# Regrouping the per-pair PSUM products of the RWKV side tasks: FT and Q products issued together, build products batched, and one product tile moved to the other PSUM pool

A Trainium2 kernel in Tile, reviewed for correctness before it was run.

## The reference

~~~python
import jax, jax.numpy as jnp
from jax import lax
import numpy as np
D_MODEL = 2048
BATCH = 1
SEQ = 512
DEPTH = 1
HEAD_DIM = 64
ATT_WIDTH = 1024
RWKV_WIDTH = 1024
MIX_WIDTH = ATT_WIDTH + RWKV_WIDTH
N_ATT_HEADS = ATT_WIDTH // HEAD_DIM
N_RWKV_HEADS = RWKV_WIDTH // HEAD_DIM
DIL_PATTERNS = ((128, 1), (512, 4), (2048, 16))
ATT_BLOCK = 128
ROPE_THETA = 10000.0
DECAY_LORA = 64
AAA_LORA = 64
GATE_LORA = 160
NORM_EPS = 1e-5
LNX_EPS = 64e-5
SHIFT_WIDTH = 3 * RWKV_WIDTH + DECAY_LORA + AAA_LORA + GATE_LORA
IN_WIDTH = 4 * ATT_WIDTH + SHIFT_WIDTH + RWKV_WIDTH
kernel_name = 'hymba_rwkv7_dilated_attention_hybrid'
def rms_norm(x, g):
    xf = x.astype(jnp.float32)
    y = xf * lax.rsqrt(jnp.mean(xf * xf, axis=-1, keepdims=True) + NORM_EPS)
    return (y * g.astype(jnp.float32)).astype(x.dtype)
def apply_rope(t, pos):
    inv_freq = ROPE_THETA ** (-jnp.arange(0, HEAD_DIM, 2, dtype=jnp.float32) / HEAD_DIM)
    ang = pos.astype(jnp.float32)[:, None] * inv_freq[None, :]
    cos = jnp.cos(ang)[None, :, None, :]
    sin = jnp.sin(ang)[None, :, None, :]
    t = t.astype(jnp.float32)
    t1, t2 = t[..., : HEAD_DIM // 2], t[..., HEAD_DIM // 2:]
    return jnp.concatenate([t1 * cos - t2 * sin, t2 * cos + t1 * sin], axis=-1)
def dilated_window_attention(q, k, v, dilation, n_back):
    B, S, H, Dh = q.shape
    L = S // dilation
    nb = -(-L // ATT_BLOCK)
    Lp = nb * ATT_BLOCK
    def to_classes(t):
        t = t.reshape(B, L, dilation, H, Dh).transpose(0, 2, 3, 1, 4)
        return jnp.pad(t, ((0, 0), (0, 0), (0, 0), (0, Lp - L), (0, 0)))
    def windows(t):
        t = jnp.pad(t, ((0, 0), (0, 0), (0, 0), (ATT_BLOCK, 0), (0, 0)))
        t = t.reshape(B, dilation, H, nb + 1, ATT_BLOCK, Dh)
        return jnp.concatenate([t[:, :, :, :-1], t[:, :, :, 1:]], axis=4)
    qb = to_classes(q).reshape(B, dilation, H, nb, ATT_BLOCK, Dh)
    kw = windows(to_classes(k))
    vw = windows(to_classes(v))
    s = jnp.einsum('bdhnqc,bdhnkc->bdhnqk', qb, kw)
    qi = jnp.arange(ATT_BLOCK)[:, None]
    ki = jnp.arange(2 * ATT_BLOCK)[None, :]
    rel = ATT_BLOCK + qi - ki
    band = (rel >= 0) & (rel <= n_back)
    blk = jnp.arange(nb)[:, None, None]
    valid = band[None] & ((blk > 0) | (ki[None] >= ATT_BLOCK))
    s = jnp.where(valid, s, -jnp.inf)
    m = jnp.max(s, axis=-1, keepdims=True)
    p = jnp.exp(s - m)
    den = jnp.sum(p, axis=-1)
    o = jnp.einsum('bdhnqk,bdhnkc->bdhnqc', p, vw) / den[..., None]
    lse = m[..., 0] + jnp.log(den)
    o = o.reshape(B, dilation, H, Lp, Dh)[:, :, :, :L].transpose(0, 3, 1, 2, 4).reshape(B, S, H, Dh)
    lse = lse.reshape(B, dilation, H, Lp)[:, :, :, :L].transpose(0, 3, 1, 2).reshape(B, S, H)
    return o, lse
def dilated_mixture_attention(q, k, v, pos):
    B, S, _ = q.shape
    q = apply_rope(q.reshape(B, S, N_ATT_HEADS, HEAD_DIM), pos) * (HEAD_DIM ** -0.5)
    k = apply_rope(k.reshape(B, S, N_ATT_HEADS, HEAD_DIM), pos)
    v = v.reshape(B, S, N_ATT_HEADS, HEAD_DIM)
    outs, lses = [], []
    for window, dilation in DIL_PATTERNS:
        o, lse = dilated_window_attention(q, k, v, dilation, window // dilation)
        outs.append(o)
        lses.append(lse)
    wts = jax.nn.softmax(jnp.stack(lses), axis=0)
    o = jnp.einsum('pbsh,pbshc->bshc', wts, jnp.stack(outs))
    return o.reshape(B, S, ATT_WIDTH)
def rwkv7_recurrence(r, w, k, v, a, b):
    B, S, H, N = r.shape
    def step(state, inp):
        r_t, w_t, k_t, v_t, a_t, b_t = inp
        sa = jnp.einsum('bhij,bhj->bhi', state, a_t)
        state = (state * w_t[:, :, None, :] + sa[..., None] * b_t[:, :, None, :]
                 + v_t[..., None] * k_t[:, :, None, :])
        y = jnp.einsum('bhij,bhj->bhi', state, r_t)
        return state, y
    xs = tuple(t.transpose(1, 0, 2, 3) for t in (r, w, k, v, a, b))
    init = jnp.zeros((B, H, N, N), jnp.float32)
    _, y = lax.scan(step, init, xs)
    return y.transpose(1, 0, 2, 3)
def rwkv7_time_mix(u, z, mu, w0, w2, a0, a2, g2, k_k, k_a, r_k, lnx_g, lnx_b):
    B, S, _ = u.shape
    R = RWKV_WIDTH
    u_prev = jnp.pad(u, ((0, 0), (1, 0), (0, 0)))[:, :S]
    u = u + (u_prev - u) * mu
    r, k, v, wl, al, gl = jnp.split(
        u, [R, 2 * R, 3 * R, 3 * R + DECAY_LORA, 3 * R + DECAY_LORA + AAA_LORA], axis=-1)
    w_log = -jax.nn.softplus(-(w0 + jnp.matmul(jnp.tanh(wl), w2))) - 0.5
    decay = jnp.exp(-jnp.exp(w_log))
    a = jax.nn.sigmoid(a0 + jnp.matmul(al, a2))
    g = jnp.matmul(jax.nn.sigmoid(gl), g2)
    def heads(t):
        return t.reshape(B, S, N_RWKV_HEADS, HEAD_DIM)
    kk = heads(k * k_k)
    kk = kk / jnp.maximum(jnp.sqrt(jnp.sum(kk * kk, axis=-1, keepdims=True)), 1e-12)
    k = k * (1.0 + (a - 1.0) * k_a)
    rh, kh, vh, ah = heads(r), heads(k), heads(v), heads(a)
    y = rwkv7_recurrence(rh, heads(decay), kh, vh, -kk, kk * ah)
    mean = jnp.mean(y, axis=-1, keepdims=True)
    var = jnp.mean(jnp.square(y - mean), axis=-1, keepdims=True)
    y = ((y - mean) * lax.rsqrt(var + LNX_EPS)).reshape(B, S, R) * lnx_g + lnx_b
    bonus = (jnp.sum(rh * kh * r_k, axis=-1, keepdims=True) * vh).reshape(B, S, R)
    return (y + bonus) * g * jax.nn.silu(z)
def setup_inputs(seed: int = 0) -> dict:
    key = jax.random.key(seed)
    ks = jax.random.split(key, 16)
    f32 = jnp.float32
    R = RWKV_WIDTH
    x = jax.random.normal(ks[0], (BATCH, SEQ, D_MODEL), f32)
    norm_g = 1.0 + 0.02 * jax.random.normal(ks[1], (DEPTH, D_MODEL), f32)
    w_in = jax.random.normal(ks[2], (DEPTH, D_MODEL, IN_WIDTH), f32) * D_MODEL ** -0.5
    shift_mu = jax.random.uniform(ks[3], (DEPTH, SHIFT_WIDTH), f32)
    w0 = jnp.linspace(-6.0, -1.0, R, dtype=f32)[None, :] + 0.1 * jax.random.normal(ks[4], (DEPTH, R), f32)
    w2 = jax.random.normal(ks[5], (DEPTH, DECAY_LORA, R), f32) * (0.1 * DECAY_LORA ** -0.5)
    a0 = 0.1 * jax.random.normal(ks[6], (DEPTH, R), f32)
    a2 = jax.random.normal(ks[7], (DEPTH, AAA_LORA, R), f32) * (0.5 * AAA_LORA ** -0.5)
    g2 = jax.random.normal(ks[8], (DEPTH, GATE_LORA, R), f32) * GATE_LORA ** -0.5
    k_k = 0.85 + 0.02 * jax.random.normal(ks[9], (DEPTH, R), f32)
    k_a = 1.0 + 0.02 * jax.random.normal(ks[10], (DEPTH, R), f32)
    r_k = -0.04 + 0.05 * jax.random.normal(ks[11], (DEPTH, N_RWKV_HEADS, HEAD_DIM), f32)
    lnx_g = 1.0 + 0.02 * jax.random.normal(ks[12], (DEPTH, R), f32)
    lnx_b = 0.02 * jax.random.normal(ks[13], (DEPTH, R), f32)
    w_out = jax.random.normal(ks[14], (DEPTH, MIX_WIDTH, D_MODEL), f32) * MIX_WIDTH ** -0.5
    final_g = 1.0 + 0.02 * jax.random.normal(ks[15], (D_MODEL,), f32)
    return {'x': x, 'norm_g': norm_g, 'w_in': w_in, 'shift_mu': shift_mu, 'w0': w0,
            'w2': w2, 'a0': a0, 'a2': a2, 'g2': g2, 'k_k': k_k, 'k_a': k_a, 'r_k': r_k,
            'lnx_g': lnx_g, 'lnx_b': lnx_b, 'w_out': w_out, 'final_g': final_g}
def reference(x, norm_g, w_in, shift_mu, w0, w2, a0, a2, g2, k_k, k_a, r_k,
              lnx_g, lnx_b, w_out, final_g):
    B, S, _ = x.shape
    pos = jnp.arange(S, dtype=jnp.int32)
    A = ATT_WIDTH
    splits = [A, 2 * A, 3 * A, 4 * A, 4 * A + SHIFT_WIDTH]
    for l in range(DEPTH):
        h = rms_norm(x, norm_g[l])
        proj = jnp.matmul(h, w_in[l]).astype(jnp.float32)
        q, k, v, z_att, u_shift, z_rwkv = jnp.split(proj, splits, axis=-1)
        att = dilated_mixture_attention(q, k, v, pos) * jax.nn.silu(z_att)
        rwk = rwkv7_time_mix(u_shift, z_rwkv, shift_mu[l], w0[l], w2[l], a0[l], a2[l],
                             g2[l], k_k[l], k_a[l], r_k[l], lnx_g[l], lnx_b[l])
        mix = jnp.concatenate([att, rwk], axis=-1).astype(x.dtype)
        x = x + jnp.matmul(mix, w_out[l])
    return rms_norm(x, final_g)
_first_inputs = setup_inputs
def setup_inputs(seed=0):
    import zlib
    import numpy as np
    out = dict(_first_inputs(seed))
    spreads = {}
    factors = {'norm_g': 5.602,
     'w2': 64.0,
     'a0': 5.931,
     'k_k': 64.0,
     'k_a': 8.0,
     'lnx_g': 64.0,
     'lnx_b': 64.0,
     'final_g': 7.548}
    for name, (base, spread) in spreads.items():
        noise = np.random.default_rng([zlib.crc32(name.encode()), seed]).standard_normal(out[name].shape)
        drawn = base * np.exp(spread * noise) if base else spread * noise
        out[name] = __import__('jax').numpy.asarray(drawn.astype(out[name].dtype))
    for name, factor in factors.items():
        out[name] = (out[name] * factor).astype(out[name].dtype)
    return out
_narrow_inputs = setup_inputs
def setup_inputs(seed=0):
    out = dict(_narrow_inputs(seed))
    wider = {'k_k': 12.0, 'lnx_g': 8.54, 'lnx_b': 7.61, 'final_g': 3.09}
    for name, times in wider.items():
        mean = out[name].mean()
        out[name] = (mean + times * (out[name] - mean)).astype(out[name].dtype)
    return out
_drawn_inputs = setup_inputs
def setup_inputs(seed=0):
    import zlib
    import numpy as np
    out = dict(_drawn_inputs(seed))
    spreads = {}
    factors = {}
    for name, (base, spread) in spreads.items():
        noise = np.random.default_rng([zlib.crc32(name.encode()), seed]).standard_normal(out[name].shape)
        drawn = base * np.exp(spread * noise) if base else spread * noise
        out[name] = __import__('jax').numpy.asarray(drawn.astype(out[name].dtype))
    for name, factor in factors.items():
        out[name] = (out[name] * factor).astype(out[name].dtype)
    return out
~~~

## The kernel before

This version passed the check below.

Parts that the change does not touch are left out, as marked.

~~~python
import math
from contextlib import ExitStack
import numpy as np
import concourse.bass as bass
import concourse.tile as tile
from concourse import mybir
from concourse.masks import make_identity
from concourse._compat import with_exitstack
F32 = mybir.dt.float32
F32R = mybir.dt.float32r
I32 = mybir.dt.int32
AF = mybir.ActivationFunctionType
ALU = mybir.AluOpType
AX = mybir.AxisListType
PSUM = bass.MemoryType.PSUM
DRAM = bass.MemoryType.DRAM
P = 128
T = 512
D = 2048
KT = D // P
NP = 8
C = 64
NCH = T // C
KAPPA = math.exp(-0.5)
EPS = 1e-5
LNX_EPS = 64e-5
VB = 352
PV = {}
# ... lines 29 to 33 left out
NPV = _o
# ... lines 35 to 103 left out
def hymba_kernel(ctx: ExitStack, tc: tile.TileContext, xT, x, wa, wb, wo, pv, w2a2, g2, fg,
# ... lines 105 to 108 left out
    V = Engine(model, nc.vector, 0.07, 0.00104)
    S = Engine(model, nc.scalar, 0.06, 0.00095)
    G = Engine(model, nc.gpsimd, 0.15, 0.0020)
    TE = Tensor(model, nc.tensor)
    Q = Queue(model, nc.sync)
    hp = ctx.enter_context(tc.tile_pool(name="hp", bufs=1))
    cp = ctx.enter_context(tc.tile_pool(name="cp", bufs=1))
    wp = ctx.enter_context(tc.tile_pool(name="wp", bufs=3))
    kp = ctx.enter_context(tc.tile_pool(name="kp", bufs=1))
    sp = ctx.enter_context(tc.tile_pool(name="sp", bufs=4))
    pm = ctx.enter_context(tc.tile_pool(name="pm", bufs=4, space=PSUM))
    pp = ctx.enter_context(tc.tile_pool(name="pp", bufs=4, space=PSUM))
    dp = ctx.enter_context(tc.tile_pool(name="dp", bufs=1, space=DRAM))
    K1N, K2N, K4N, RAWN, AHEAD = 6, 20, 9, 2, 2
    def k2(shape, name, dt=F32):
        return kp.tile(shape, dt, tag="k2", bufs=K2N, name=name)
    def k1(shape, name, dt=F32):
        return kp.tile(shape, dt, tag="k1", bufs=K1N, name=name)
    def k4(shape, name, dt=F32):
        return kp.tile(shape, dt, tag="k4", bufs=K4N, name=name)
    def ps(name, shape=(P, 512)):
        return pp.tile(list(shape), F32, tag="ps", name=name)
    def small(shape, name, bufs=12, dt=F32):
        return sp.tile(shape, dt, tag=f"s{shape[1]}", bufs=4 if shape[1] == 4 else bufs, name=name)
    pvt = cp.tile([P, NPV], F32, name="pvt")
# ... lines 134 to 136 left out
    csts = cp.tile([P, 576], F32, name="csts")
    ident = csts[:, 0:128]
    qmask = csts[:, 128:192]
    fmask = csts[:, 192:320]
    gmask = [csts[:, 320:448], csts[:, 448:576]]
    bmt = cp.tile([P, 2 * P], F32, name="bmt")
    ones = k2([P, P], "ones")
    V.memset(ones, 1.0)
    bonesr = cp.tile([P, P], F32R, name="bonesr")
    hw0 = cp.tile([P, 16], F32, name="hw0")
    omu = cp.tile([P, 27], F32, name="omu")
    V.tensor_scalar(omu, pvt[:, 0:27], -1.0, 1.0, ALU.mult, ALU.add)
    warm = cp.tile([P, 1], F32, name="warm")
    S.activation(warm, ones[:, 0:1], AF.Tanh)
    hth, htl, normed = [], [], []
    rstd = cp.tile([P, T], F32, name="rstd")
    rtok = cp.tile([P, 4], F32, name="rtok")
    xt_b, xq_b, Lb = [], [], []
    def prologue():
# ... lines 156 to 173 left out
        for k in range(KT):
# ... lines 175 to 178 left out
            hh = hp.tile([P, T], F32R, tag=f"hh{k}", name=f"hh{k}")
            hl = hp.tile([P, T], F32R, tag=f"hl{k}", name=f"hl{k}")
# ... lines 181 to 198 left out
        for i in range(2):
            xq_b.append(dp.tile([NCH, P, 32], F32, name=f"xq{i}"))
            xt_b.append(cp.tile([P, NCH, C], F32, name=f"xtf{i}"))
            Lb.append(cp.tile([P, NCH, P], F32, name=f"L{i}"))
        start(later(), 23.7)
    def later():
# ... lines 205 to 210 left out
        for i in range(2):
            G.memset(xt_b[i], 0.0)
            G.tensor_copy(Lb[i][H[i], :, H[i]], ident[H[i], H[i]][:, None, :].to_broadcast([64, NCH, C]))
            yield 0.5, G
    def rms(acc):
        pr = ps("pr")
        for t in range(4):
            TE.matmul(pr[:, t:t + 1], acc[:, t * P:(t + 1) * P], ones[:, 0:1], start=True, stop=True)
        ms = small([P, 4], "ms")
        V.tensor_scalar(ms, pr[:, 0:4], 1.0 / D, EPS, ALU.mult, ALU.add)
# ... lines 221 to 225 left out
        yield 1.266, dg
        prb = ps("prb")
        TE.matmul(prb, ones, dg, start=True, stop=True)
        V.tensor_copy(rstd, prb)
        normed.append(True)
    chunks = []
    extra = {3}
    class Feeder:
# ... lines 234 to 236 left out
        def load(self, i=None, nparts=1):
# ... lines 238 to 249 left out
            raw = self.raw.get(i) if part else wp.tile([P, 1024], F32, tag="raw", bufs=RAWN, name=f"raw{i}_{name}")
# ... lines 251 to 255 left out
        def split(self, part, nparts=2, i=None):
# ... lines 257 to 261 left out
            if part == 0:
                if i in extra:
                    self.hl[i] = (k4([P, 1024], f"whi{i}", F32R), k4([P, 1024], f"wlo{i}", F32R))
                else:
                    self.hl[i] = (wp.tile([P, 1024], F32R, tag="whi", name=f"whi{i}"),
                                  wp.tile([P, 1024], F32R, tag="wlo", name=f"wlo{i}"))
# ... lines 268 to 325 left out
    CAP, SHARE, DEBT = 0.8, 1.4, 2.4
# ... lines 327 to 363 left out
    def run_main():
        for kind, name, fn in items:
            if kind == "c":
                fn()
            elif kind == "a":
                acc_ps = pm.tile([P, T], F32, tag="mm", name=f"mm_{name}")
# ... lines 370 to 381 left out
            elif kind == "aa":
                accs = [pm.tile([P, T], F32, tag="mm", name=f"mm_{nm}") for nm in name]
# ... lines 384 to 397 left out
            elif kind == "h":
                accs = [pm.tile([P, 256], F32, tag="mm", name=f"mh{t}") for t in range(4)]
# ... lines 400 to 412 left out
            elif kind == "t":
                hl = [feed.get() for _ in range(4)]
                for t in range(4):
                    tsl = slice(t * P, (t + 1) * P)
                    a = pp.tile([P, 256], F32, tag="ps", name=f"mt{t}")
# ... lines 418 to 424 left out
            else:
                n = VB if kind == "v" else 512
                while deferred and kind == "v":
                    deferred.pop(0)[1]()
                pool, tag = (pp, "ps") if kind == "o" and name % 2 else (pm, "mm")
                acc_ps = [pool.tile([P, 512], F32, tag=tag, name=f"m{kind}{name}{t}") for t in range(4)]
                hs_, ls_ = (hth, htl) if kind == "v" else (mh, ml)
                for kc in range(8):
                    hi, lo = feed.get()
                    for kk in range(2):
                        k = kc * 2 + kk
                        for t in range(4):
                            o = acc_ps[t][:, 0:n]
                            tsl = slice(t * P, (t + 1) * P)
                            TE.matmul(o, hs_[k][:, tsl], hi[:, kk, :], start=(k == 0), stop=False)
                            step()
                            TE.matmul(o, hs_[k][:, tsl], lo[:, kk, :], start=False, stop=False)
                            step()
                            TE.matmul(o, ls_[k][:, tsl], hi[:, kk, :], start=False, stop=(k == KT - 1))
                            feed.tick(kk * 4 + t)
                            step()
                after(2, lambda f=fn, a=acc_ps: f(a))
    def until(cond):
        while not cond():
            idle(0.2)
    def drain():
        while sides or deferred:
            step()
            idle(1.0)
    def shift_evac(src, mu, name, rows=P, scaled=True):
        u = k2([P, T + 1], f"u_{name}")
        G.memset(u[:rows, 0:1], 0.0)
        if scaled:
            V.tensor_tensor(u[:rows, 1:T + 1], src, rstd[:rows], ALU.mult)
        else:
            S.copy(u[:rows, 1:T + 1], src)
        d = k2([P, T], f"d_{name}")
        S.activation(d[:rows], u[:rows, 1:T + 1], AF.Copy, scale=omu[:rows, mu:mu + 1])
        V.scalar_tensor_tensor(d[:rows], u[:rows, 0:T], pvt[:rows, mu:mu + 1], d[:rows], ALU.mult, ALU.add)
        return d
    def flip_t(o, i, idn, row):
        if row == 0:
            TE.transpose(o, i, idn)
        else:
            TE.matmul(o, i, idn, start=True, stop=True)
    spill = {}
    def spill_out(key, t):
        d = dp.tile([P, T], F32, name=f"sp_{key}")
        Q.dma_start(d, t)
        spill[key] = d
    H = [slice(0, 64), slice(64, 128)]
    def evac(o, i, scale=None):
        if V.busy + 0.1 < S.busy:
            if scale is None:
                V.tensor_copy(o, i)
            else:
                V.tensor_scalar(o, i, scale, None, ALU.mult)
        elif scale is None:
            S.copy(o, i)
        else:
            S.activation(o, i, AF.Copy, scale=scale)
    state = {}
    scanned, solved, merged, built, half = set(), set(), set(), set(), {}
    def c3(t):
        return t.rearrange("p (c t) -> p c t", t=C)
    def hilo(src, name):
        hi = k2([P, T], f"h_{name}", F32R)
        lo = k2([P, T], f"l_{name}", F32R)
        S.activation(hi, src, AF.Copy)
        V.tensor_tensor(lo, src, hi.bitcast(F32), ALU.subtract)
        return hi, lo
    def blocks(dst, src, flip, name):
        z = k2([P, NCH, C], name)
        V.transpose(z.rearrange("p c t -> p (c t)"), src)
        yield 0.1, z
        for h in range(2):
            for i in range(2):
                for j in range(2):
                    if not flip and i == j:
                        continue
                    r = 64 * h + 32 * i
                    ro = 64 * (1 - h if flip else h) + 32 * j
                    evac(dst(h)[ro:ro + 32, :, 32 * i:32 * i + 32], z[r:r + 32, :, 32 * j:32 * j + 32])
                    yield 0.3
    wsp = {}
    def wprep(p):
        pc = slice(p * P, (p + 1) * P)
        wst = k1([P, 2, P], f"wst{p}")
        for h in range(2):
            Q.dma_start(wst[H[h]], w2a2[:, pc].rearrange("(j p) n -> p j n", j=2))
        yield 0.304, wst
        wsh = cp.tile([P, 2, P], F32R, tag="wsh", bufs=1, name=f"wsh{p}")
        wsl = cp.tile([P, 2, P], F32R, tag="wsl", bufs=1, name=f"wsl{p}")
        S.activation(wsh, wst, AF.Copy)
        yield 0.1, wsh
        V.tensor_tensor(wsl, wst, wsh.bitcast(F32), ALU.subtract)
        wsp[p] = (wsh, wsl)
    def pre(p, r, k, v):
        wsh, wsl = wsp.pop(p)
        kk = k2([P, T], f"kk{p}")
        S.activation(kk, k, AF.Copy, scale=col("k_k", p))
        sq = k2([P, T], f"sq{p}")
        S.activation(sq, kk, AF.Square)
        yield 0.0, sq
        zq = k2([P, T], f"zq{p}")
        V.transpose(zq, sq)
        rq, rt = (sp.tile([P, 32], F32, tag=n, bufs=1, name=f"{n}{p}") for n in ("rq", "rt"))
        G.memset(rq[:, 16:32], 0.0)
        V.tensor_reduce(rq[:, 0:16].rearrange("p (b c) -> p c b", b=2), zq.rearrange("p (c b s) -> p c b s", b=2, s=32), AX.X, ALU.add)
        V.transpose(rt, rq)
        yield 0.0, rt
        ssd = dp.tile([2, NCH, 2, 2, 32], F32, name=f"ssd{p}")
        for h in range(2):
            for i in range(2):
                for b in range(2):
                    r0 = 64 * h + 32 * i + 8 * b
                    Q.dma_start(ssd[i, :, h, b], rt[r0:r0 + 8])
        ssb = sp.tile([P, 2, 32], F32, tag="ssb", bufs=2, name=f"ssb{p}")
        for g in range(4):
            Q.dma_start(ssb[32 * g:32 * g + 32], ssd.rearrange("i c h b t -> (c h b) i t"))
        yield 0.0
        pw = ps(f"pw{p}")
        TE.matmul(pw, wsh[:, 0, :], tws[0], start=True, stop=False)
        TE.matmul(pw, wsl[:, 0, :], tws[0], start=False, stop=True)
        sw = k2([P, T], f"sw{p}")
        S.activation(sw, pw, AF.Tanh, bias=hw0[:, p:p + 1], scale=0.5)
        S.activation(sw, sw, AF.Copy, scale=0.5, bias=0.5)
        yield 1.0
        pa = ps(f"pa{p}")
        TE.matmul(pa, wsh[:, 1, :], tws[1], start=True, stop=False)
        TE.matmul(pa, wsl[:, 1, :], tws[1], start=False, stop=True)
        a = k2([P, T], f"a{p}")
        S.activation(a, pa, AF.Tanh, bias=hw0[:, 8 + p:9 + p], scale=0.5)
        S.activation(a, a, AF.Copy, scale=0.5, bias=0.5)
        cum = k2([P, T], f"cum{p}")
        for j in range(2):
            V.tensor_tensor_scan(cum[:, j * 256:j * 256 + 256], bmt, sw[:, j * 256:j * 256 + 256], 0.0, ALU.mult, ALU.add)
        yield 0.2, cum
        W = k2([P, NCH, C + 1], f"W{p}")
        G.memset(W[:, :, 0:1], 1.0)
        S.activation(W[:, :, 1:C + 1], c3(cum), AF.Exp, scale=-KAPPA)
        wi = k2([P, NCH, C], f"wi{p}")
        S.activation(wi, c3(cum), AF.Exp, scale=KAPPA)
        yield 0.1, W
        bt = k2([P, T], f"bt{p}")
        V.tensor_tensor(bt, kk, a, ALU.mult)
        Fa = k2([P, NCH, C], f"Fa{p}")
        V.scalar_tensor_tensor(Fa, c3(kk), -1.0, W[:, :, 0:C], ALU.mult, ALU.mult)
        V.tensor_tensor(c3(bt), c3(bt), wi, ALU.mult)
        wc = small([P, NCH], f"wc{p}")
        V.tensor_copy(wc[:, :, None], W[:, :, C:C + 1])
        yield 0.1, bt
        pM = ps(f"pM{p}", (P, NCH, C))
        for c in range(NCH):
            for h in range(2):
                TE.matmul(pM[H[h], c, :], bt[H[h], c * C:(c + 1) * C], Fa[H[h], c, :], start=True, stop=True)
        mc = k1([P, NCH, 32], f"mc{p}")
        mo = k1([P, NCH, 32], f"mo{p}")
        for h in range(2):
            r0 = 64 * h
            evac(mc[r0:r0 + 32], pM[r0:r0 + 32, :, 0:32])
            evac(mc[r0 + 32:r0 + 64], pM[r0 + 32:r0 + 64, :, 32:64])
        for h in range(2):
            r0 = 64 * h
            evac(mo[r0:r0 + 32], pM[r0:r0 + 32, :, 32:64])
        yield 0.1, mc
        md = dp.tile([NCH, P, 32], F32, name=f"md{p}")
        Q.dma_start(md.rearrange("c p t -> p c t"), mc)
        while p >= 1 and p - 1 not in solved:
            yield 0.5
        Mp = k4([P, 32, 32], f"Mp{p}")
        for g in range(4):
            Q.dma_start(Mp[32 * g:32 * g + 32], md.rearrange("c (q s) t -> (c q) s t", s=32))
        half[p] = mo
        rn2 = sp.tile([P, 32], F32, tag="rn2", bufs=2, name=f"rn2_{p}")
        V.tensor_tensor(rn2, ssb[:, 0, :], ssb[:, 1, :], ALU.add)
        V.tensor_scalar(rn2, rn2, 1e-24, None, ALU.max)
        V.reciprocal(rn2, rn2)
        start(subst(p, Mp, rn2), 0.06, Mp, rn2, rank=-1)
        V.tensor_scalar(a, a, -1.0, col("k_a", p), ALU.add, ALU.mult)
        V.scalar_tensor_tensor(k, a, 1.0, k, ALU.add, ALU.mult)
        rk = k2([P, T], f"rk{p}")
        V.scalar_tensor_tensor(rk, r, col("r_k", p), k, ALU.mult, ALU.mult)
        yield 0.1, rk
        rh, rl = hilo(rk, f"rk{p}")
        yield 0.1, rl
        pb = ps(f"pb{p}")
        TE.matmul(pb, bonesr, rh, start=True, stop=False)
        TE.matmul(pb, bonesr, rl, start=False, stop=True)
        bn = k2([P, T], f"bn{p}")
        V.tensor_tensor(bn, pb, v, ALU.mult)
        yield 0.1, bn
        spill_out(f"bn{p}", bn)
        while p >= 1 and p - 1 not in built:
            yield 0.5
        L = Lb
        X = [k4([P, NCH, P], f"X{h}_{p}") for h in range(2)]
        for h in range(2):
            S.copy(X[h][H[h], :, H[h]], ident[H[h], H[h]][:, None, :].to_broadcast([64, NCH, C]))
            V.tensor_tensor(L[h][H[h], :, H[1 - h]], c3(k)[H[h]], wi[H[h]], ALU.mult)
            G.tensor_tensor(X[h][H[h], :, H[1 - h]], c3(r)[H[h]], W[H[h], :, 1:C + 1], ALU.mult)
        yield 0.1, L[0], L[1]
        FT = k4([P, NCH, P], f"FT{p}")
        for q in range(2):
            pF = ps(f"pF{p}{q}", (P, 4, P))
            for c4 in range(4):
                c = 4 * q + c4
                for h in range(2):
                    TE.matmul(pF[H[h], c4, :], Fa[H[h], c, :], L[h][H[h], c, :], start=True, stop=True)
            V.tensor_tensor(FT[:, 4 * q:4 * q + 4, :], pF, fmask[:, None, :].to_broadcast([P, 4, P]), ALU.mult)
            yield 0.3
        yield 0.1, X[0], X[1]
        pQ = ps(f"pQ{p}", (P, NCH, C))
        for c in range(NCH):
            for h in range(2):
                TE.matmul(pQ[H[1 - h], c, :], bt[H[h], c * C:(c + 1) * C], X[h][H[h], c, H[1 - h]], start=True, stop=True)
        for h in range(2):
            o = H[1 - h]
            V.tensor_tensor(X[h][o, :, H[1 - h]], pQ[o], qmask[o, None, :].to_broadcast([64, NCH, C]), ALU.mult)
        yield 0.2
        yield from blocks(lambda h: X[h][:, :, H[h]], bt, True, f"zb{p}")
        A = [k2([P, NCH, C], f"A{h}_{p}") for h in range(2)]
        yield from blocks(lambda h: A[h], v, True, f"zv{p}")
        for h in range(2):
            G.memset(A[h][H[h], 0, :], 0.0)
        state[p] = dict(X=X, L=L, FT=FT, A=A, xt=xt_b[p % 2], wc=wc)
        yield 0.5
    def subst(p, Mp, rn2):
        while p >= 1 and p - 1 not in solved:
            yield 0.287
        V.tensor_tensor(Mp, Mp, rn2[:, None, :].to_broadcast([P, 32, 32]), ALU.mult)
        XT = sp.tile([P, 8, 32], F32, tag="XT", bufs=1, name=f"XT{p}")
        tmp = sp.tile([P, 8, 32], F32, tag="Xtmp", bufs=1, name=f"Xtmp{p}")
        G.memset(XT, 0.0)
        for g in range(4):
            V.tensor_copy(XT.rearrange("p c t -> p (c t)")[32 * g:32 * g + 32, 8 * g:8 * g + 232:33],
                          rn2[32 * g:32 * g + 32, 8 * g:8 * g + 8])
        yield 0.1, XT
        for j in range(31):
            n = 31 - j
            G.tensor_tensor(tmp[:, :, j + 1:32], XT[:, :, j:j + 1].to_broadcast([P, 8, n]),
                            Mp[:, j, j + 1:32][:, None, :].to_broadcast([P, 8, n]), ALU.mult)
            G.tensor_tensor(XT[:, :, j + 1:32], XT[:, :, j + 1:32], tmp[:, :, j + 1:32], ALU.add)
            yield -1.5, G
        solved.add(p)
        xq = xq_b[p % 2]
        for g in range(4):
            Q.dma_start(xq.rearrange("c (q g s) t -> g (c q) s t", q=4, g=4)[g], XT[32 * g:32 * g + 32])
        start(merges(p), rank=0)
        start(build(p), rank=0)
        start(scan(p), rank=0)
    def merges(p):
        while p >= 2 and p - 2 not in scanned:
            yield 2.16
        mo, xt, xqv = half.pop(p), xt_b[p % 2], xq_b[p % 2].rearrange("c p t -> p c t")
        xd = k1([P, NCH, 32], f"xd{p}")
        Q.dma_start(xd, xqv)
        for r in range(0, P, 32):
            Q.dma_start(xt[r:r + 32, :, r % 64:r % 64 + 32], xqv[r:r + 32])
        yield 0.531, xd
        def merge(lhs, xs, tag, blocks):
            xn = k1([P, NCH, 32], f"xn{tag}{p}")
            V.transpose(xn.rearrange("p c t -> p (c t)"), xs.rearrange("p c t -> p (c t)"))
            yield 0.1, xn
            zp = ps(f"zp{tag}{p}", (P, 2, NCH, 32))
            for c in range(NCH):
                for r0, r1 in blocks:
                    TE.matmul(zp[r1:r1 + 32, 0, c, :], lhs(r0, c), xn[r0:r0 + 32, c, :], start=True, stop=True)
            zs = k1([P, NCH, 32], f"zs{tag}{p}")
            S.copy(zs[32:64], zp[32:64, 0])
            V.tensor_copy(zs[96:128], zp[96:128, 0])
            yield 0.08, zs
            for c in range(NCH):
                for r0, r1 in blocks:
                    TE.matmul(zp[r0:r0 + 32, 1, c, :], zs[r1:r1 + 32, c, :], xs[r1:r1 + 32, c, :],
                              start=True, stop=True)
            return zp
        zp = yield from merge(lambda r0, c: mo[r0:r0 + 32, c, :], xd, "b", [(0, 32), (64, 96)])
        S.copy(xt[0:32, :, 32:64], zp[0:32, 1])
        V.tensor_copy(xt[64:96, :, 32:64], zp[64:96, 1])
        yield 0.345, xt
        merged.add(p)
    def build(p):
        while p not in state or p not in merged:
            yield 0.5
        st = state[p]
        X, L, FT, xt = (st[n] for n in ("X", "L", "FT", "xt"))
        for q in range(2):
            z = ps(f"zf{p}{q}", (P, 4, P))
            for c4 in range(4):
                for h in range(2):
                    TE.matmul(z[H[1 - h], c4, :], xt[H[h], 4 * q + c4, :], FT[H[h], 4 * q + c4, :], start=True, stop=True)
            for h in range(2):
                evac(L[h][H[1 - h], 4 * q:4 * q + 4, :], z[H[1 - h]])
            yield 0.3
        for q in range(2):
            for h in range(2):
                gp = ps(f"gp{p}{q}{h}", (P, 4, P))
                for c4 in range(4):
                    TE.matmul(gp[:, c4, :], L[h][:, 4 * q + c4, :], X[h][:, 4 * q + c4, :], start=True, stop=True)
                V.tensor_tensor(X[h][:, 4 * q:4 * q + 4, :], gp, gmask[h][:, None, :].to_broadcast([P, 4, P]), ALU.mult)
                yield 0.3
        built.add(p)
    def scan(p):
        while p not in built or (p >= 1 and p - 1 not in scanned):
            yield 0.5
        st = state.pop(p)
        GG, A, wc = (st[n] for n in ("X", "A", "wc"))
        yc = k2([P, NCH, C], f"yc{p}")
        for c in range(NCH):
            if c % 4 == 0:
                Y = ps(f"Y{p}{c}", (P, 2, 4, C))
            for h in range(2):
                TE.matmul(Y[:, h, c % 4, :], GG[h][:, c, :], A[h][:, c, :], start=True, stop=True)
            if c < NCH - 1:
                for h in range(2):
                    evac(A[h][H[h], c + 1, :], Y[H[h], h, c % 4, :], wc[H[h], c:c + 1])
                yield 0.1, A[0], A[1]
            if c % 4 == 3:
                for h in range(2):
                    evac(yc[H[h], c - 3:c + 1, :], Y[H[1 - h], h])
        scanned.add(p)
        bn = k2([P, T], f"bnl{p}")
        Q.dma_start(bn, spill[f"bn{p}"])
        yield 0.1, yc
        mean = small([P, NCH], f"mean{p}")
        V.tensor_reduce(mean, yc, AX.X, ALU.add)
        V.tensor_scalar(mean, mean, -1.0 / 64, None, ALU.mult)
        V.tensor_tensor(yc, yc, mean[:, :, None].to_broadcast([P, NCH, C]), ALU.add)
        ysq = k2([P, NCH, C], f"ysq{p}")
        S.activation(ysq, yc, AF.Square)
        yield 1.308, ysq
        var = small([P, NCH], f"var{p}")
        V.tensor_reduce(var, ysq, AX.X, ALU.add)
        V.tensor_scalar(var, var, 1.0 / 64, LNX_EPS, ALU.mult, ALU.add)
        yield 2.175, var
        rs = yield from rsqrt(var, f"gn{p}")
        V.tensor_tensor(yc, yc, rs[:, :, None].to_broadcast([P, NCH, C]), ALU.mult)
        yield 0.348, yc
        yt_ = k2([P, NCH, C], f"yt{p}")
        V.transpose(yt_.rearrange("p c t -> p (c t)"), yc.rearrange("p c t -> p (c t)"))
        yield from blocks(lambda h: yt_, yc.rearrange("p c t -> p (c t)"), False, f"zy{p}")
        yield 0.0, yt_
        yb = k2([P, T], f"yb{p}")
        S.activation(yb, yt_.rearrange("p c t -> p (c t)"), AF.Identity, bias=col("lnx_b", p), scale=col("lnx_g", p))
        G.tensor_tensor(yb, yb, bn, ALU.add)
        yield 2.6, yb
        spill_out(f"y{p}", yb)
    def rsqrt(vv, name):
        n = vv.shape[1]
        t = small([P, n], f"rt_{name}")
        y = small([P, n], f"ry_{name}")
        V.tensor_scalar(t.bitcast(I32), vv.bitcast(I32), 1, None, ALU.logical_shift_right)
        V.tensor_scalar(y.bitcast(I32), t.bitcast(I32), -1.0, float(0x5F3759DF), ALU.mult, ALU.add)
        for _ in range(3):
            V.scalar_tensor_tensor(t, y, -0.5, y, ALU.mult, ALU.mult)
            V.tensor_tensor(t, t, vv, ALU.mult)
            V.scalar_tensor_tensor(y, t, 1.5, y, ALU.add, ALU.mult)
            yield 0.0, y
        return y
    rp, am = [], []
    def att_consts():
        for i in range(2):
            c_ = Lb[0].rearrange("p c t -> p (c t)")[:, i * T:(i + 1) * T]
            Q.dma_start(c_, rope[i])
            G.tensor_tensor(c_, c_, rstd, ALU.mult)
            rp.append(c_)
        for i, (o_, n_) in enumerate(((0, 384), (384, 384), (768, 512))):
            m_ = (Lb[1].rearrange("p c t -> p (c t)")[:, 0:T], Lb[1].rearrange("p c t -> p (c t)")[:, T:2 * T], xt_b[0].rearrange("p c t -> p (c t)"))[i]
            Q.dma_start(m_[:, 0:n_], amask[:, o_:o_ + n_])
            am.append(m_)
    def att_mask(t):
        return (am[0][:, 0:128], am[0][:, 128:384], am[1][:, 0:384], am[2])[t]
    vt = []
    glt = {}
    def v_alloc():
        for t in range(4):
            vt.append(k4([P, 1024], f"vt{t}"))
    def v_evac(b, acc_ps):
        n = VB if b < 2 else VB - 32
        for t in range(4):
            dst = vt[t][:, b * VB:b * VB + n]
            if t % 2:
                S.activation(dst, acc_ps[t][:, 0:n], AF.Copy, scale=rtok[:, t:t + 1])
            else:
                V.tensor_scalar(dst, acc_ps[t][:, 0:n], rtok[:, t:t + 1], None, ALU.mult)
        if b == 2:
            gtok = k1([P, 4, 32], "gtok")
            for t in range(4):
                S.activation(gtok[:, t, :], acc_ps[t][:, n:VB], AF.Copy, scale=rtok[:, t:t + 1])
            start(gl32(gtok), 1.023)
    def sig(dst, src):
        S.activation(dst, src, AF.Tanh, scale=0.5)
        V.tensor_scalar(dst, dst, 0.5, 0.5, ALU.mult, ALU.add)
    def gl32(gtok):
        pg = ps("pg32")
        for t in range(4):
            TE.transpose(pg[0:32, t * P:(t + 1) * P], gtok[:, t, :], ident)
        d = shift_evac(pg[0:32], PV["mu_gl"] + 1, "gl32", rows=32, scaled=False)
        sig(d[0:32], d[0:32])
        yield 0.16, d
        dup = k2([P, T], "dup32")
        for q in range(4):
            Q.dma_start(dup[32 * q:32 * q + 32], d[0:32])
        yield 0.36, dup
        g = k2([P, T], "g32s", F32R)
        stack(g, dup, (slice(32, 64), slice(96, 128)))
        glt[2] = g
    rots = {}
    def rope_evac(g, i, p_):
        j, half = divmod(i, 2)
        m = rots.setdefault((g, j), {})
        if half == 0:
            for n, rr in ((0, 0), (3, 1)):
                m[n] = k2([P, T], f"m{n}_{g}{j}")
                V.tensor_tensor(m[n], p_, rp[rr], ALU.mult)
        else:
            for n, rr in ((1, 1), (2, 0)):
                m[n] = k2([P, T], f"m{n}_{g}{j}")
                V.tensor_tensor(m[n], p_, rp[rr], ALU.mult)
            G.tensor_tensor(m[0], m[0], m[1], ALU.subtract)
            G.tensor_tensor(m[2], m[2], m[3], ALU.add)
            start(assemble(g, j, (m[0], m[2])), 0.1, m[0], m[2])
    pairs = {}
    def assemble(g, j, rot):
        raws = []
        for pr_ in range(2):
            for h in range(2):
                raw_ = k2([P, T], f"{'qk'[j]}a_{g}{pr_}{h}")
                for d in range(2):
                    for i in range(2):
                        s0 = 32 * (2 * pr_ + h)
                        d0 = 64 * d + 32 * i
                        Q.dma_start(raw_[d0:d0 + 32, :], rot[i][s0:s0 + 32, :])
                raws.append(raw_)
            yield 5.1
        yield 0.225, *raws
        for pr_ in range(2):
            tl_ = pairs.setdefault(2 * g + pr_, {})
            if j == 0:
                q_ = k4([P, 2, T], f"q_{g}{pr_}", F32R)
                for h in range(2):
                    raw_ = raws[2 * pr_ + h]
                    S.activation(q_[:, h, :], raw_, AF.Copy)
                    r = H[1 - h]
                    V.tensor_tensor(q_[r, h, :], raw_[r], q_[r, h, :].bitcast(F32), ALU.subtract)
                tl_["q"] = q_
            else:
                for h in range(2):
                    raw_ = raws[2 * pr_ + h]
                    kd = k2([P, T], f"kd_{g}{pr_}{h}", F32R)
                    klo = k2([P, T], f"kl_{g}{pr_}{h}", F32R)
                    S.activation(kd, raw_, AF.Copy)
                    V.tensor_tensor(klo, raw_, kd.bitcast(F32), ALU.subtract)
                    tl_["k", h] = kd
                    tl_["kl", h] = klo
            yield 2.874
        if j == 1:
            start(att(g))
    def two(pa, t):
        o = 256 if t == 3 else 0
        return pa[:, o:o + 768].rearrange("p (j c) -> p j c", j=2)[:, :, t * P - o:t * P - o + P]
    def att(g):
        units = [(2 * g + pr_, t) for pr_ in range(2) for t in range(4)]
        po, ssb_, pts = {}, {}, {}
        for u in range(len(units) + 2):
            if u < len(units):
                pair, t = units[u]
                tl_ = pairs[pair]
                n = max(256, 128 * (t + 1))
                nv = 128 * (t + 1)
                tsl = slice(t * P, (t + 1) * P)
                for h in range(2):
                    sc = ps(f"s{pair}{h}{t}")
                    TE.matmul(sc[:, 0:n], tl_["q"][:, h, tsl], tl_["k", h][:, 0:n], start=True, stop=False)
                    TE.matmul(sc[:, 0:n], tl_["q"][:, h, tsl], tl_["kl", h][:, 0:n], start=False, stop=True)
                    ss = k2([P, T], f"ss{pair}{h}{t}")
                    nm = small([P, 1], f"nm{pair}{h}{t}")
                    V.tensor_tensor_reduce(ss[:, 0:nv], sc[:, 0:nv], att_mask(t), -0.125, 3.0e38,
                                           ALU.add, ALU.min, accum_out=nm)
                    den = small([P, 1], f"den{pair}{h}{t}")
                    S.activation(ss[:, 0:nv], ss[:, 0:nv], AF.Exp, bias=nm, scale=-1.0, accum_out=den)
                    ssb_[u, h] = (ss, den)
            if u >= 2:
                pair, t = units[u - 2]
                if t == 3:
                    po[pair] = pm.tile([P, T], F32, tag="mm", name=f"po{pair}")
                    for j in range(4):
                        for h in range(2):
                            hd = (2 * pair + h) * 64
# ... lines 915 to 928 left out
            if 1 <= u <= len(units):
                pair, t = units[u - 1]
                for h in range(2):
# ... lines 932 to 934 left out
                    pa, pb = pts[pair, h]
                    pt = ps(f"pt{pair}{h}{t}")
                    for j in range(t + 1):
                        TE.transpose(pt[:, j * P:(j + 1) * P], ss[:, j * P:(j + 1) * P], ident)
# ... lines 939 to 953 left out
    def gl128_evac(p_):
        d = shift_evac(p_, PV["mu_gl"], "gl128")
        sig(d, d)
        glt[0] = cp.tile([P, T], F32R, tag="ph", bufs=2, name="g128h")
        glt[1] = cp.tile([P, T], F32R, tag="ph", bufs=2, name="g128l")
# ... lines 959 to 967 left out
    def gate_g(p):
# ... lines 969 to 973 left out
        gh = cp.tile([P, 2, P], F32R, tag="wsh", bufs=1, name=f"gh{p}")
        gl = cp.tile([P, 2, P], F32R, tag="wsl", bufs=1, name=f"gl{p}")
# ... lines 976 to 981 left out
        yield 1.611, gl
        pg = ps(f"pg{p}")
        TE.matmul(pg, gh[:, 0, :], glt[0], start=True, stop=False)
        TE.matmul(pg, gh[:, 0, :], glt[1], start=False, stop=False)
        TE.matmul(pg, gl[:, 0, :], glt[0], start=False, stop=False)
        TE.matmul(pg, gl[:, 1, :], glt[2], start=False, stop=True)
        V.tensor_tensor(yl[8 + p], yl[8 + p], pg, ALU.mult)
        gated.add(8 + p)
# ... lines 990 to 1004 left out
    KO = list(range(8, 16)) + list(range(8))
    mh, ml = [], []
    def mix_split():
        for i, f in enumerate(KO):
            while mix[f] is None:
                yield 4.614
            h_ = hp.tile([P, T], F32R, tag=f"hh{i}", name=f"mh{f}")
            l_ = hp.tile([P, T], F32R, tag=f"hl{i}", name=f"ml{f}")
# ... lines 1013 to 1018 left out
    ssq = cp.tile([P, 4, 5], F32, name="ssq")
# ... lines 1020 to 1066 left out
    def lora_stack(t_):
# ... lines 1068 to 1072 left out
        for j in range(2):
            tw = cp.tile([P, T], F32R, tag="ph", bufs=2, name=f"tws{j}")
# ... lines 1075 to 1082 left out
    NZ, EARLY = 7, {2: 1, 3: 1, 4: 1, 5: 1, 6: 1}
# ... lines 1084 to 1124 left out
    def pre_out():
        drain()
        for nb in range(4):
            f_ = k2([P, 512], f"fg{nb}")
            Q.dma_start(f_, fg[nb * 512:(nb + 1) * 512][None, :].to_broadcast([P, 512]))
            fgt.append(f_)
        residual(0)
# ... lines 1132 to 1135 left out
    add_half(3, 0, half_evac, False)
    add_half(3, 1, last_evac, True)
    prologue()
    run_main()
    drain()
def _consts():
# ... lines 1142 to 1156 left out
    rope = np.stack([np.tile(np.cos(ang).T, (4, 1)), np.tile(np.sin(ang).T, (4, 1))]).astype(np.float32)
# ... lines 1158 to 1169 left out
def _layout(inp):
    f = {k: np.asarray(v) for k, v in inp.items()}
    A = 1024
# ... lines 1173 to 1222 left out
def kernel(**inputs):
# ... lines 1224 to 1228 left out
    for name, a in arrs.items():
        arrays[f"in_{name}_dram"] = a
        args.append(nc.dram_tensor(f"in_{name}_dram", a.shape, mybir.dt.from_np(a.dtype), kind="ExternalInput").ap())
    args.append(nc.dram_tensor("out_0_dram", (T, D), F32, kind="ExternalOutput").ap())
# ... lines 1233 to 1237 left out
~~~

## The change

The change makes the tensor engine work in longer bursts inside `pre` and `build`. In `pre`, both halves of the `FT` product and the whole `pQ` product are issued back to back, and the masked evacuations follow. `pQ` now comes from the `mm` pool, so the three banks needed at once do not all come from the four `ps` slots. In `build`, both `zf` products are issued before their four evacuations, which removes yields between short matmul groups.

~~~diff
--- before.py
+++ after.py
@@ -622,23 +622,20 @@
         for h in range(2):
             S.copy(X[h][H[h], :, H[h]], ident[H[h], H[h]][:, None, :].to_broadcast([64, NCH, C]))
             V.tensor_tensor(L[h][H[h], :, H[1 - h]], c3(k)[H[h]], wi[H[h]], ALU.mult)
             G.tensor_tensor(X[h][H[h], :, H[1 - h]], c3(r)[H[h]], W[H[h], :, 1:C + 1], ALU.mult)
-        yield 0.1, L[0], L[1]
+        yield 0.1, L[0], L[1], X[0], X[1]
         FT = k4([P, NCH, P], f"FT{p}")
-        for q in range(2):
-            pF = ps(f"pF{p}{q}", (P, 4, P))
-            for c4 in range(4):
-                c = 4 * q + c4
-                for h in range(2):
-                    TE.matmul(pF[H[h], c4, :], Fa[H[h], c, :], L[h][H[h], c, :], start=True, stop=True)
-            V.tensor_tensor(FT[:, 4 * q:4 * q + 4, :], pF, fmask[:, None, :].to_broadcast([P, 4, P]), ALU.mult)
-            yield 0.3
-        yield 0.1, X[0], X[1]
-        pQ = ps(f"pQ{p}", (P, NCH, C))
+        pF = [ps(f"pF{p}{q}", (P, 4, P)) for q in range(2)]
+        pQ = pm.tile([P, NCH, C], F32, tag="mm", name=f"pQ{p}")
+        for c in range(NCH):
+            for h in range(2):
+                TE.matmul(pF[c // 4][H[h], c % 4, :], Fa[H[h], c, :], L[h][H[h], c, :], start=True, stop=True)
         for c in range(NCH):
             for h in range(2):
                 TE.matmul(pQ[H[1 - h], c, :], bt[H[h], c * C:(c + 1) * C], X[h][H[h], c, H[1 - h]], start=True, stop=True)
+        for q in range(2):
+            V.tensor_tensor(FT[:, 4 * q:4 * q + 4, :], pF[q], fmask[:, None, :].to_broadcast([P, 4, P]), ALU.mult)
         for h in range(2):
             o = H[1 - h]
             V.tensor_tensor(X[h][o, :, H[1 - h]], pQ[o], qmask[o, None, :].to_broadcast([64, NCH, C]), ALU.mult)
         yield 0.2
@@ -708,16 +705,16 @@
         while p not in state or p not in merged:
             yield 0.5
         st = state[p]
         X, L, FT, xt = (st[n] for n in ("X", "L", "FT", "xt"))
+        z = [ps(f"zf{p}{q}", (P, 4, P)) for q in range(2)]
+        for c in range(NCH):
+            for h in range(2):
+                TE.matmul(z[c // 4][H[1 - h], c % 4, :], xt[H[h], c, :], FT[H[h], c, :], start=True, stop=True)
         for q in range(2):
-            z = ps(f"zf{p}{q}", (P, 4, P))
-            for c4 in range(4):
-                for h in range(2):
-                    TE.matmul(z[H[1 - h], c4, :], xt[H[h], 4 * q + c4, :], FT[H[h], 4 * q + c4, :], start=True, stop=True)
             for h in range(2):
-                evac(L[h][H[1 - h], 4 * q:4 * q + 4, :], z[H[1 - h]])
-            yield 0.3
+                evac(L[h][H[1 - h], 4 * q:4 * q + 4, :], z[q][H[1 - h]])
+        yield 0.3
         for q in range(2):
             for h in range(2):
                 gp = ps(f"gp{p}{q}{h}", (P, 4, P))
                 for c4 in range(4):
~~~

## The check

The check is the build for the chip, then a run in the instruction-level simulator with its race detector on. The run must end, and the outputs must be finite and agree with the reference within bounds. The ways it can end:

A. it passes
B. a data race: two accesses to the same memory (SBUF, PSUM or DRAM) that nothing orders, a PSUM bank conflict among them
C. a semaphore race: a wait that different increments can meet, or an increment or clear that is not ordered with a wait and can change what the wait sees
D. deadlock or hang: instructions wait on each other for ever, whether the build finds the cycle, the simulator stops, or the run times out
E. NaN or inf turns up in an output or on the way
F. wrong values: finite, but they differ from the reference by more than the check allows
G. a read of memory that was never written or still holds another tile's data, or an access out of bounds
H. the build refuses the kernel: no space, an operand or instruction that the hardware rules do not allow, or a check of the builder such as low-precision accumulation
I. the chip stops the program with an error

## The review, before the run

**Capacity and shapes.** `pm` and `pp` hold four one-bank slots each, which is all eight banks. `pQ` as `[P, NCH, C]` F32 is 8·64·4 = 2048 bytes, one bank, the same as an `mm` accumulator. Each `pF[q]` and `z[q]` is 4·128·4 = 2048 bytes. No pool grows.

**Indexing.** `pF[c // 4][H[h], c % 4, :]` with `Fa[H[h], c, :]` covers the same (q, c4) pairs as `c = 4 * q + c4`. The same holds for `z[c // 4]` with `xt[H[h], c, :]` and `FT[H[h], c, :]`. All 16 blocks are written before any mask or evacuation reads them.

**Written bits.** Every changed matmul has `start=True, stop=True`. The Trainium skill's PSUM page says such a start clears bits over bank × quadrants but leaves the data. Nothing accumulates across columns here, so interleaving the groups is harmless. The two `h` halves fall in different quadrants, as before.

**Races.** `pF[0]`, `pF[1]` and `pQ` are separate tiles in separate banks. Vector reads come later in trace order and get tracked dependencies. In `build`, `evac` may split the two halves of a bank between V and S. Those are different quadrants, and the old code did the same.

**L, X and xt reuse.** `pre(p)` writes `Lb` only after `p - 1 not in built` clears. `built.add(p)` still follows the last `gp`. `FT` is complete before `state[p]` is set, and `build` waits for that. The `X[h][o, :, H[1 - h]]` half is written only after the `pQ` matmuls have read the raw half `X[h][H[h], c, H[1 - h]]`. Those are different partitions.

**The `ps` slots.** `pre` now holds two until `FT` has its k4 slot. A generous k4 count at that point is X(p-2) 2, X(p-1) 2, FT(p-1) 1, Mp(p) 1, X(p) 2 and FT(p) 1. That is 9, against `K4N` = 9. `FT` therefore does not have to wait for `scan(p-1)`, which needs `ps` for `Y`. `build`'s two `z` tiles drain into `L`, which is permanently allocated, so they hold on to nothing.

**The `mm` slots: least trusted.** `pQ` now joins the first-write order of the main accumulators.
- During "a" items, about two accumulators are open: the current one and one whose evacuation is deferred. `pQ` is the third of four. Its inputs `bt` and `X` are traced earlier, and by the count above X(p) has k4 room, so later accumulators queued behind it do not feed it.
- During a "v" block all four slots are held, and `pQ(7)` may be traced in the middle. It then waits for `v_evac`.
- The remaining "v" matmuls need only `hth`/`htl` and weights from `wp`, none of which depends on `pQ`. Other ready PE work can pass the blocked `pQ`.
- `v_evac` needs `vt` from k4 and, for `b == 2`, `gtok` from k1. The k4 first writes ahead of `vt` are X(7) and FT(7), and neither needs `pQ`. `mo` and the merge tiles in k1 drain through `merges`, which does not read `pQ` either.
- `gp(7)` does depend on `pQ` and can block later `ps` first writes, but neither the "v" stream nor `v_evac` uses `ps`. The cost is a stall, with no cycle found.
- `rope_evac` reads `rp`, which sits in `Lb[0]`, so those projections belong after the last build. `po`, also in `mm`, already shows a side task using this pool.

The left-out item list and "aa" groups prevent a complete proof. A four-accumulator group whose evacuation needs k2 tiles queued behind `yc(p)` would be dangerous; nothing shown does this while `pre` runs.

**Yields and Python.** `yield 0.1, L[0], L[1], X[0], X[1]` passes the same tile objects as the two former yields. The list comprehensions close over `p` correctly.

**Numerics.** Products, masks and precision are unchanged.

Chances: A 0.80, B 0.03, C 0.01, D 0.10, E 0.01, F 0.02, G 0.01, H 0.02, I 0.00.

Forecast: A

## The result

The version deadlocked.

~~~text
DeadlockException: Deadlock detected!
Tile raw77_v1_6061 (needed by I-6062, InstDMACopy from kernel.py::102) is waiting for a slot of tag 'raw' of pool 'wp' (bufs=2); all of that tag's slots are held by raw75_v1_5884, raw76_v1_5961.
Tile pQ7_6008 (needed by I-6025, InstMatmult from kernel.py::93) is waiting for a slot of tag 'mm' of pool 'pm' (bufs=4); all of that tag's slots are held by mv00_5561, mv01_5562, mv02_5563, mv03_5564.
If the tiles on a line above must be live at the same time, raise bufs= for their tag or give some of them another tag.
  line 1230, in kernel: with tile.TileContext(nc) as tc:
~~~

## Why

**The fault.** The lines at fault are in `pre`: `pQ = pm.tile([P, NCH, C], F32, tag="mm", name=f"pQ{p}")`, followed by the matmuls into it. In the version that passed, `pQ` came from `ps(...)`. It now competes with the main stream's accumulators for the four `mm` slots.

The holders are `mv00` to `mv03`. The name `f"m{kind}{name}{t}"` with kind "v", block 0 and t from 0 to 3 gives exactly these. The "v" branch creates all four at once, so one block fills the whole tag.

**Code order.** The holders are numbered 5561 to 5564, the waiter `pQ7` 6008, so the holders come first. After tile 6008 come 16 `pF` matmuls (8 values of `c` times 2 of `h`), 6009 to 6024. I-6025 is therefore the first `pQ` matmul, at `c` = 0 and `h` = 0.

Side tasks such as `pre(7)` are advanced by the `step()` calls between the main stream's matmuls. The block is evacuated only later, through `after(2, lambda f=fn, a=acc_ps: f(a))` or the flush at the next "v" block. If every use of `mv00` to `mv03` stood before I-6025 in the code, and none of them waited for work behind it, nothing about `pQ7` could hold those slots. So some use stands after it: remaining matmuls of the block, `v_evac`, or both.

**The cycle.** `pQ7` waits for an `mm` slot. The slots wait for whatever is left of block 0 and for `v_evac(0, ...)`.
- On the Tensor engine, any remaining block matmuls were traced after I-6025.
- On the Vector engine, `V.tensor_tensor(X[h][o, :, H[1 - h]], pQ[o], ...)` comes before the even-`t` half of `v_evac`.

If an engine keeps its traced order past the blocked instruction, each side waits for the other.

**The `raw` line.** `raw77` is loaded after `pQ7` in the code, and its holders `raw75` and `raw76` before. All three names carry `v1`, so they hold weights fetched ahead for the next "v" block. They are freed by splits, whose bodies are left out, that feed the same main stream. It reads as back-pressure rather than a second fault, since `RAWN` is unchanged from the version that passed.

**What is not involved.** The `build` hunk allocates only from `ps`, which the message does not name. The index regrouping and the merged yield carry the same data as before.

**Repair (not run).** The smallest is `pQ = ps(f"pQ{p}", (P, NCH, C))` with the rest kept. It removes the edge from `pQ` to a block that holds all four accumulators. Three `ps` slots are then wanted together. If `pQ` has to wait for one, the `FT` multiplies free the `pF` banks on the Vector engine, and they do not read `pQ`. If that is too tight, the old `pre` hunk is the form that passed, though it has not been run with the new `build`. The tool's hint to raise `bufs=` does not fit for `mm`: `pm` and `pp` have four banks each, and PSUM has eight.

**Not settled.** The wrappers that issue instructions, the feeder's split order and the item list are left out. Whether the Tensor engine, the Vector engine or both closed the loop is not shown. Why later block work did not pass `pQ7` is also inferred. That the message shows one slot-waiter on the Tensor engine and one on the DMA path fits engines stalled at their heads, but does not prove it.

## On a chip

The build stops at the deadlock, so no program reaches a chip. The same engine order put on the chip with semaphore waits would hang, since the Trainium skill's page on debugging hangs names an unsatisfiable set of dependencies or semaphore waits as a cause. That the order would be the same rests on the inference above.

## The review in hindsight

The review found the right place. It named "The `mm` slots: least trusted", saw that "During a "v" block all four slots are held, and `pQ(7)` may be traced in the middle", and then argued the cycle away.

The step that most lacked support is "Other ready PE work can pass the blocked `pQ`." It was taken as a promise that the block's later matmuls would overtake. The review then asked whether those matmuls need `pQ` as data and whether the slots `v_evac` writes into depend on it. It did not ask what stands behind `pQ` on each engine.

On the Vector engine it never placed the `X` mask, which reads `pQ`, ahead of the `V.tensor_scalar` in `v_evac`. For a `pQ` traced inside the block, the visible code shows this: all four accumulators are created together, `step()` runs between their matmuls, and the evacuation is deferred until after the block. Those lines were reason to forecast D in place of "The cost is a stall, with no cycle found.", although the left-out item list keeps the overlap of `pre(7)` with a "v" block from being proved beforehand.

The remark about `po` as precedent was also weak, because `po` is not shown being traced inside a block that holds all four slots.

## What to carry to other kernels

When a tile moves to another pool, find every stretch of code in which one user holds all slots of that tag, and check whether the newcomer can be traced inside it. If the holder's last use stands after the newcomer's first write, treat it as a deadlock unless the release is shown to run without waiting for, or passing on any engine that keeps its traced order, the newcomer or work that waits for it. Do not close the case with "other work may be reordered". Count tile and instruction numbers in the message to place waiter and holder before reading any second waiting line as a separate fault.
